# Scaled matrix product of a batch with an added tensor

A Trainium2 kernel in Tile, and a series of changes to it. Each change is traced through the code, then its result is given.

The kernel treats x as 64 row tiles of 128 rows and computes `scale * x @ weight + add_value` with bf16 operands and fp32 accumulation. The sync queue follows `STREAM`, loading x into the 16 tile slots of `xs` and add_value into the 32 slots of `ao`, and storing finished slots. The weight passes through `ao` slots 24 to 31 and is cast into `w_bf` by the vector engine before add_value takes those slots. ScalarE and GpSimd copy x as bf16 into `va`, VectorE transposes it into `xt`, TensorE multiplies into `mm`, and VectorE combines `mm` with `ao` in place. This is ordered by hand-written semaphores, nearly all of it inside one critical block: `x_sem`, `w_sem`, `a_sem`, `by_act`, `by_pool`, `turned`, `casts`, `done`, `made`, `o_sem`, `aside_sem` and `end_sem`.

## The reference

~~~python
import numpy as np
def setup_inputs():
    batch, m, k, n = 16, 512, 1024, 768
    return {
        "x": np.random.randn(batch, m, k).astype(np.float32),
        "weight": np.random.randn(k, n).astype(np.float32),
        "scale": np.float32(0.1),
        "add_value": np.random.randn(batch, m, n).astype(np.float32),
    }
def reference(x: np.ndarray, weight: np.ndarray, scale: float,
              add_value: np.ndarray) -> np.ndarray:
    return (scale * np.matmul(x, weight) + add_value).astype(np.float32)
import numpy as _np_drawn
_drawn = setup_inputs
def setup_inputs():
    _np_drawn.random.seed(67363958)
    return _drawn()
~~~

## The kernel

This version passes the check below.

~~~python
import dataclasses
from contextlib import ExitStack
import concourse.bass as bass
import concourse.tile as tile
from concourse import mybir
from concourse._compat import with_exitstack
P = 128
G = 8
R = 16
X_SLOTS = 16
A_SLOTS = 32
CUT = 512
MM_BUFS = 4
XT_TILES = 4
VA_BUFS = 2
MOVE = 4
AHEAD = 4
HALF_BLOCK, PAST, SYNC_AT = 64, 4, 4
STREAM = [
    ("w", 0, 4), ("w", 4, 4), ("a", 0, 8),
    ("x", 8, 8), ("a", 8, 8), ("x", 16, 8), ("a", 16, 16), ("x", 24, 8),
    ("x", 32, 8), ("a+", 16, 16), ("o", 0, 8), ("o", 9, 6), ("a", 32, 8), ("x", 40, 8),
    ("a", 40, 8), ("x", 48, 8), ("o", 16, 8), ("o", 24, 8), ("a", 48, 8), ("x", 56, 4),
    ("x", 60, 4), ("a", 56, 8), ("o", 32, 16), ("o", 48, 12),
    ("o", 60, 4),
]
FIRST, ENDING = (0, 8), 48
PAIR, TURN_AT = slice(8, 16, 7), 2
BY_POOL = [(122, 6), (0, 98), (98, 24)]
@with_exitstack
def kernel_body(
    ctx: ExitStack,
    tc: tile.TileContext,
    x: bass.AP,
    weight: bass.AP,
    scale: float,
    add_value: bass.AP,
    out: bass.AP,
):
    nc = tc.nc
    bf16 = mybir.dt.bfloat16
    fp32 = mybir.dt.float32
    x_f = x.flatten_outer_dims()
    add_f = add_value.flatten_outer_dims()
    out_f = out.flatten_outer_dims()
    M, K = x_f.shape
    _, N = weight.shape
    T = M // P
    KC = K // (2 * P)
    KJ = 2 * KC
    x_v = x_f.rearrange("(g p t) k -> p g t k", p=P, t=R)
    add_v = add_f.rearrange("(g p t) n -> p g t n", p=P, t=R)
    out_v = out_f.rearrange("(g p t) n -> p g t n", p=P, t=R)
    w_v = weight.rearrange("(c p r) n -> p c (r n)", p=P, r=2)
    def rows(view, s, n):
        assert s // R == (s + n - 1) // R
        return view[:, s // R, s % R:s % R + n, :]
    psum = ctx.enter_context(
        tc.tile_pool(name="psum", bufs=1, space=bass.MemoryType.PSUM))
    xs = nc.alloc_sbuf_tensor("xs", [P, X_SLOTS, K], fp32).ap()
    const = ctx.enter_context(tc.tile_pool(name="const", bufs=1))
    ao = const.tile([P, A_SLOTS, N], fp32, name="ao")
    w_bf = const.tile([P, KJ, N], bf16, name="w_bf")
    va = [const.tile([P, MOVE * KC, 4, 64], bf16, name=f"va{i}") for i in range(VA_BUFS)]
    xt = const.tile([P, XT_TILES, KC, P], fp32, name="xt")
    mm = psum.tile([P, MM_BUFS, 1024], fp32, name="mm")
    end_sem = nc.alloc_semaphore("ending")
    w_sem = [tc.alloc_semaphore(f"w{i}") for i in range(2)]
    x_sem = [tc.alloc_semaphore(f"x{i}") for i in range(X_SLOTS // MOVE)]
    a_sem = tc.alloc_semaphore("a")
    o_sem = [tc.alloc_semaphore(f"o{i}") for i in range(2)]
    aside_sem = tc.alloc_semaphore("aside")
    by_act, by_pool, pool_go, turned, casts, done, made = (
        tc.alloc_semaphore(name)
        for name in ("by_act", "by_pool", "pool_go", "turned", "casts", "done", "made"))
    TURNED = MOVE * VA_BUFS
    MADE = TURNED + 2 + MM_BUFS - 2
    W_AT = A_SLOTS - KJ
    def slot(t):
        return t % A_SLOTS
    def store_pair(eng, p, n):
        assert PAIR.stop <= R and PAIR.stop <= A_SLOTS
        eng.dma_start(out_v[p:p + n, 0, PAIR, :], ao[p:p + n, PAIR, :], single_packet=True).then_inc(aside_sem, 16)
    def sync_engine(eng):
        groups, stores, known = 0, [], {}
        def need(sem, value):
            if known.get(sem, 0) < value:
                eng.wait_ge(sem, value)
                known[sem] = value
        for at, (op, s, n) in enumerate(STREAM):
            if at == SYNC_AT:
                eng.addr_align(HALF_BLOCK, offset=PAST, max_nops=0)
            last = s + n - 1
            if op == "w":
                dst = ao[:, W_AT + s:W_AT + s + n, :].rearrange("p (c r) n -> p c (r n)", r=2)
                move, sem = eng.dma_start(dst, w_v[:, s // 2:(s + n) // 2, :]), w_sem[s // 4]
            elif op == "x":
                k = s % X_SLOTS
                if last >= X_SLOTS:
                    moved = 8 * (last + 1 - X_SLOTS) // MOVE
                    need(by_act, moved)
                    need(by_pool, moved)
                move = eng.dma_start(xs[:, k:k + n, :], rows(x_v, s, n))
                sem = x_sem[k // MOVE]
            elif op == "a":
                if groups:
                    need(a_sem, 16 * groups)
                if last == A_SLOTS - 1:
                    need(casts, KJ)
                if s <= PAIR.start + A_SLOTS <= last:
                    need(aside_sem, 16 * len(BY_POOL))
                if s >= A_SLOTS:
                    i = next(j for j, (a, b) in enumerate(stores) if a <= last - 1 - A_SLOTS < a + b)
                    need(o_sem[i % 2], 16 * (i // 2 + 1))
                move = eng.dma_start(ao[:, slot(s):slot(s) + n, :], rows(add_v, s, n))
                sem = a_sem
                groups += 1
            elif op == "a+":
                need(a_sem, 16 * groups)
                eng.sem_inc(a_sem, 16 * (n // G - 1))
                groups += n // G - 1
                continue
            else:
                i = len(stores)
                if i > 1:
                    need(o_sem[i % 2], 16 * (i // 2))
                need(made, MADE + last + 1)
                move = eng.dma_start(rows(out_v, s, n), ao[:, slot(s):slot(s) + n, :])
                sem = o_sem[i % 2] if s < ENDING else end_sem
                stores.append((s, n))
            move.then_inc(sem, 16)
            if op == "x" and n == 2 * MOVE:
                eng.sem_inc(x_sem[k // MOVE + 1], 16)
    def mover(eng, copy, parity, count, go=None, first=0, turns=T // X_SLOTS):
        if go is None:
            eng.preload_act_table(mybir.ActivationFunctionType.Copy)
        with eng.Fori(16 * (first + 1), 16 * (first + turns) + 1, 16) as i:
            for q in range(X_SLOTS // MOVE):
                eng.wait_ge(x_sem[q], i)
                eng.wait_ge(turned, i + (4 * q - 12) if q < 3 else i)
                if go is not None:
                    eng.sem_inc(go, 1)
                k = MOVE * q
                src = xs[:, k:k + MOVE, :].rearrange("p i (c b k) -> p (i c) b k", b=4, k=64)
                for a in (parity, parity + 2):
                    for b in range(4):
                        copy(va[q % VA_BUFS][32 * b:32 * b + 32, :, a, :],
                             src[32 * a:32 * a + 32, :, b, :]).then_inc(count, 1)
    def vector_engine(eng):
        ao_g = ao.rearrange("p (g t) n -> p g t n", t=G)
        def cast_w(s, n):
            eng.wait_ge(w_sem[s // 4], 16)
            eng.tensor_copy(w_bf[:, s:s + n, :], ao[:, W_AT + s:W_AT + s + n, :]).then_inc(casts, n)
        def turn(move, half, moves=None):
            if half == 0:
                eng.wait_ge(by_act, moves)
                eng.wait_ge(by_pool, moves)
            q = 2 * half * KC
            eng.transpose(
                xt[:, 2 * half:2 * half + 2, :, :].rearrange("p i c m -> p (i c m)"),
                va[move % VA_BUFS][:, q:q + 2 * KC, :, :].bitcast(fp32).rearrange("p c a k -> p (c a k)"),
            ).then_inc(turned, 2)
        def finish(pair, at, products):
            eng.wait_ge(done, products)
            a = ao_g[:, at, 2 * pair:2 * pair + 2, :]
            q = 2 * (pair % 2)
            eng.scalar_tensor_tensor(
                a, mm[:, q:q + 2, 0:N], float(scale), a,
                op0=mybir.AluOpType.mult, op1=mybir.AluOpType.add).then_inc(made, 2)
        def group(i, at, last):
            eng.wait_ge(a_sem, i)
            for p in range(4):
                finish(p, at, i + (4 * p - 12) if p < 3 else i)
                if p < 2 or not last:
                    turn(1 if p < 2 else 0, p % 2, i + 8 if p == 2 else i)
        cast_w(0, 4)
        cast_w(4, 4)
        turn(0, 0, 8)
        turn(0, 1)
        with eng.Fori(16, 2 * T, 16) as i:
            group(i, bass.ds((i // 16 + A_SLOTS // G - 1) % (A_SLOTS // G), 1), False)
        s = slot(T - G) // G
        group(2 * T, slice(s, s + 1), True)
    def product(eng, acc, x_j, w_j, j):
        eng.ldweights(x_j, tile_position=(0, 0))
        for n0, n1 in ((0, CUT), (CUT, N)):
            m = eng.add_instruction(mybir.InstMatmult(
                start_tensor_calc=(j == 0), stop_tensor_calc=(j == KJ - 1),
                tile_size=(P, P), tile_position=(0, 0), ldweights=False,
                name=nc.get_next_instruction_name(), engine=eng.engine,
                ins=[eng.lower_ap(w_j[:, n0:n1]), eng.lower_ap(x_j, for_matmul_weights=True)],
                outs=[eng.lower_ap(acc[:, n0:n1])]))
        return m
    def tensor_engine(eng):
        eng.sem_inc(x_sem[1], 16)
        eng.sem_inc(turned, TURNED)
        eng.sem_inc(made, MADE)
        eng.wait_ge(casts, KJ)
        with eng.Fori(TURNED + 2, TURNED + 2 + T, XT_TILES) as i:
            for q in range(XT_TILES):
                if q % 2 == 0:
                    eng.wait_ge(turned, i + q if q else i)
                    eng.wait_ge(made, i + q if q else i)
                for j in range(KJ):
                    x2 = xt[:, q, j // 2, :].bitcast(bf16).rearrange("p (m r) -> p r m", r=2)
                    m = product(eng, mm[:, q, :], x2[:, j % 2, :], w_bf[:, j, :], j)
                if q % 2:
                    m.then_inc(done, 4)
    for eng in (nc.scalar, nc.vector):
        eng.addr_align(HALF_BLOCK, offset=PAST, max_nops=0)
    s, n = FIRST
    place = dataclasses.replace(xs[:, s:s + n, :], dep_tracking_offset=P * X_SLOTS * K)
    first = nc.sync.dma_start(place, rows(x_v, s, n))
    first.then_inc(x_sem[0], 16)
    tc.no_tile_sem_insts.add(first.ins.name)
    with tc.tile_critical(no_gpsimd_drain=True):
        sync_engine(nc.sync)
        mover(nc.scalar, nc.scalar.copy, 0, by_act)
        mover(nc.gpsimd, nc.gpsimd.tensor_copy, 1, by_pool, pool_go, 0, TURN_AT)
        nc.gpsimd.wait_ge(made, MADE + PAIR.stop)
        for p, n in BY_POOL:
            store_pair(nc.gpsimd, p, n)
        nc.gpsimd.addr_align(HALF_BLOCK, offset=PAST, max_nops=0)
        mover(nc.gpsimd, nc.gpsimd.tensor_copy, 1, by_pool, pool_go, TURN_AT, T // X_SLOTS - TURN_AT)
        vector_engine(nc.vector)
        tensor_engine(nc.tensor)
    ctx.close()
    tc.close()
    tc.compile()
    ending = 16 * sum(op == "o" and s >= ENDING for op, s, n in STREAM)
    nc.sync.wait_ge(end_sem, ending).then_inc(end_sem, -ending)
_INS = ['x', 'weight', 'scale', 'add_value']
_OUTS = [((16, 512, 768), 'float32')]
_NUMBERS = {'scale': 0.10000000149011612}
def kernel(**inputs):
    import numpy as _np
    import concourse.bacc as _bacc
    import concourse.tile as _tile
    from concourse import mybir as _mybir
    from concourse.bass_utils import run_bass_kernel_spmd as _run
    nc = _bacc.Bacc("TRN2", target_bir_lowering=False, num_devices=1)
    arrays, args = {}, []
    for name in _INS:
        if name in _NUMBERS:
            args.append(_NUMBERS[name])
            continue
        a = _np.ascontiguousarray(inputs[name])
        if a.dtype.kind in "iu":
            a = a.astype(_np.int64)
        arrays[f"in_{name}_dram"] = a
        args.append(nc.dram_tensor(f"in_{name}_dram", a.shape, _mybir.dt.from_np(a.dtype), kind="ExternalInput").ap())
    for i, (shape, dtype) in enumerate(_OUTS):
        dt = _mybir.dt.from_np(_np.dtype(dtype))
        args.append(nc.dram_tensor(f"out_{i}_dram", shape, dt, kind="ExternalOutput").ap())
    with _tile.TileContext(nc) as tc:
        kernel_body(tc, *args)
    r = _run(nc, [arrays], core_ids=[0])
    got = tuple(r.results[0][f"out_{i}_dram"] for i in range(len(_OUTS)))
    return got[0]
~~~

## The check

Each version is built for the chip and then run in the instruction-level simulator with its race detector on. The run must end, and the outputs must be finite and agree with the reference within bounds. A version can fail by a data race (a PSUM bank conflict among them), a semaphore race, a deadlock, NaN or inf, wrong values, a read of memory that it has not written, or a refusal by the build. The simulator fills memory that was never written with NaN and refuses most reads of bytes that still belong to an earlier tile. Tile gives a tile its slot at its first write; tiles of one tag take their slots in the order in which the code first writes them, while other ready work may be reordered; a deadlock over slots is found when the kernel is built.

## Change 1, to the kernel above

~~~diff
--- before.py
+++ after.py
@@ -150,7 +150,7 @@
         ao_g = ao.rearrange("p (g t) n -> p g t n", t=G)
         def cast_w(s, n):
             eng.wait_ge(w_sem[s // 4], 16)
-            eng.tensor_copy(w_bf[:, s:s + n, :], ao[:, W_AT + s:W_AT + s + n, :]).then_inc(casts, n)
+            eng.tensor_copy(w_bf[:, s:s + n, :], ao[:, s:s + n, :]).then_inc(casts, n)
         def turn(move, half, moves=None):
             if half == 0:
                 eng.wait_ge(by_act, moves)
~~~

The change makes `cast_w` read its weight rows from `ao[:, s:s + n, :]` in place of `ao[:, W_AT + s:W_AT + s + n, :]`. Two things are to be checked: whether the `ao` slots that `cast_w` reads are those filled by the transfers that raise `w_sem`, and whether every add_value load into the slots that `cast_w` reads is ordered against those reads.

With `W_AT = A_SLOTS - KJ`, which is 32 - 8 = 24, the entries `("w", 0, 4)` and `("w", 4, 4)` write `ao` slots 24 to 27 and 28 to 31 and raise `w_sem[0]` and `w_sem[1]`. `cast_w(0, 4)` waits for `w_sem[0]` at 16 and now reads slots 0 to 3; `cast_w(4, 4)` reads slots 4 to 7. No weight transfer fills any slot that is read.

The first writer of slots 0 to 7 is `("a", 0, 8)`, the third entry of `STREAM`, and it raises `a_sem`. The vector queue first waits on `a_sem` in `group`, after both casts, so nothing orders this load before the reads.

The Trainium skill's page "DMA: Bandwidth & Descriptors" says that each engine consumes its ring's descriptors in order. When `w_sem[0]` reaches 16, the 3 MiB add_value load is queued behind the 1.5 MiB second weight transfer. The first cast therefore reads bytes of `ao` that nothing has written. Filled slots would still hold add_value where the weight belongs.

Verdict: it reads memory that it has not written, or goes out of bounds.

Result: the version read memory that it had not written, or went out of bounds.

~~~text
RuntimeError: Attempt to read data for sbuf tensor ao_61 (id: 7) accessed memory that's uninitialized
~~~

## Change 2, to the kernel above

~~~diff
--- before.py
+++ after.py
@@ -15,9 +15,9 @@
 VA_BUFS = 2
 MOVE = 4
 AHEAD = 4
-HALF_BLOCK, PAST, SYNC_AT = 64, 4, 4
+HALF_BLOCK, PAST, SYNC_AT = 64, 4, 2
 STREAM = [
-    ("w", 0, 4), ("w", 4, 4), ("a", 0, 8),
+    ("a", 0, 8),
     ("x", 8, 8), ("a", 8, 8), ("x", 16, 8), ("a", 16, 16), ("x", 24, 8),
     ("x", 32, 8), ("a+", 16, 16), ("o", 0, 8), ("o", 9, 6), ("a", 32, 8), ("x", 40, 8),
     ("a", 40, 8), ("x", 48, 8), ("o", 16, 8), ("o", 24, 8), ("a", 48, 8), ("x", 56, 4),
@@ -81,6 +81,10 @@
     def store_pair(eng, p, n):
         assert PAIR.stop <= R and PAIR.stop <= A_SLOTS
         eng.dma_start(out_v[p:p + n, 0, PAIR, :], ao[p:p + n, PAIR, :], single_packet=True).then_inc(aside_sem, 16)
+    def load_weight(eng):
+        for s in (0, 4):
+            dst = ao[:, W_AT + s:W_AT + s + 4, :].rearrange("p (c r) n -> p c (r n)", r=2)
+            eng.dma_start(dst, w_v[:, s // 2:s // 2 + 2, :], single_packet=True).then_inc(w_sem[s // 4], 16)
     def sync_engine(eng):
         groups, stores, known = 0, [], {}
         def need(sem, value):
@@ -91,10 +95,7 @@
             if at == SYNC_AT:
                 eng.addr_align(HALF_BLOCK, offset=PAST, max_nops=0)
             last = s + n - 1
-            if op == "w":
-                dst = ao[:, W_AT + s:W_AT + s + n, :].rearrange("p (c r) n -> p c (r n)", r=2)
-                move, sem = eng.dma_start(dst, w_v[:, s // 2:(s + n) // 2, :]), w_sem[s // 4]
-            elif op == "x":
+            if op == "x":
                 k = s % X_SLOTS
                 if last >= X_SLOTS:
                     moved = 8 * (last + 1 - X_SLOTS) // MOVE
@@ -216,6 +217,8 @@
     with tc.tile_critical(no_gpsimd_drain=True):
         sync_engine(nc.sync)
         mover(nc.scalar, nc.scalar.copy, 0, by_act)
+        nc.gpsimd.wait_ge(x_sem[0], 16)
+        load_weight(nc.gpsimd)
         mover(nc.gpsimd, nc.gpsimd.tensor_copy, 1, by_pool, pool_go, 0, TURN_AT)
         nc.gpsimd.wait_ge(made, MADE + PAIR.stop)
         for p, n in BY_POOL:
~~~

The change moves the two weight loads from the sync queue to `load_weight` on the GpSimd queue, behind a wait on `x_sem[0]`, and adjusts `STREAM` and `SYNC_AT`. Two things are to be checked: whether the add_value load into `ao` slots 24 to 31 comes after both weight loads and their casts, and whether the `x_sem[0]` wait is met without any progress that depends on `w_sem`.

`load_weight` fills `ao` slots 24 to 27 and raises `w_sem[0]` by 16, then slots 28 to 31 with `w_sem[1]`. Each `cast_w` waits for its semaphore at 16, reads the same four slots and adds 4 to `casts`. The next writer of these slots is `("a", 16, 16)`. Its `last` is 31, so `need(casts, KJ)` holds it until `casts` is 8, when both loads have landed and both casts are finished. The earlier add_value loads fill slots 0 to 15 only.

`x_sem[0]` gets its first 16 from `first`, issued ahead of the critical block. The next transfer that raises it, `("x", 16, 8)`, needs `by_pool` at 16, and GpSimd adds to `by_pool` only in `mover`, behind `load_weight`. So 16 means that all of `first` has landed, and nothing before it waits on `w_sem`.

GpSimd's first two moves ask `turned` for 4 and 8, and `tensor_engine` supplies 8 at its start. With two entries gone, `SYNC_AT` of 2 still falls on `("a", 8, 8)`.

Verdict: it passes the check.

Result: the version passed the check.

## Change 3, on top of change 2

~~~diff
--- before.py
+++ after.py
@@ -217,7 +217,7 @@
     with tc.tile_critical(no_gpsimd_drain=True):
         sync_engine(nc.sync)
         mover(nc.scalar, nc.scalar.copy, 0, by_act)
-        nc.gpsimd.wait_ge(x_sem[0], 16)
+        nc.gpsimd.wait_ge(x_sem[0], 1)
         load_weight(nc.gpsimd)
         mover(nc.gpsimd, nc.gpsimd.tensor_copy, 1, by_pool, pool_go, 0, TURN_AT)
         nc.gpsimd.wait_ge(made, MADE + PAIR.stop)
~~~

The change lowers the GpSimd queue's wait on `x_sem[0]` in front of `load_weight` from 16 to 1. Two things are to be checked: whether a wait for 1 on `x_sem[0]`, which a transfer raises by 16, is one the race detector accepts, and whether every later GpSimd read of `xs` has its own wait for the full count.

`first` carries eight row tiles over 128 partitions and ends in `first.then_inc(x_sem[0], 16)`. The Trainium skill's page "DMA: Bandwidth & Descriptors" says that such a transfer is split over 16 engines, that each posts its own +1 when its share has landed, and that only the full 16 means all data landed. The next transfer that raises `x_sem[0]`, `("x", 16, 8)`, needs `by_pool` at 16, which GpSimd supplies only after this wait. A value of 1 can therefore come only from part of `first`. `nc.gpsimd.wait_ge(x_sem[0], 1)` passes with up to fifteen shares outstanding, which is a semaphore race.

In `mover`, `eng.wait_ge(x_sem[q], i)` starts with `i` at 16, so the `q` = 0 wait covers all of `first`, including the tiles of `q` = 1. `x_sem[2]` at 16 likewise covers all of `("x", 8, 8)`. Every `xs` read has its full count.

`load_weight` does not touch `xs`, so a chip would not be harmed. The early wait alone breaks the check's rule.

Verdict: it fails with a semaphore race.

Result: the version failed with a semaphore race.

~~~text
SemaphoreRace: Pool (I-192) waits for semaphore $103 x0 >= 1, which can be met part-way through SP (I-69) (incremented it to 16): on hardware the wait may pass before all of it has landed.
~~~

## Change 4, on top of change 2

~~~diff
--- before.py
+++ after.py
@@ -80,7 +80,7 @@
         return t % A_SLOTS
     def store_pair(eng, p, n):
         assert PAIR.stop <= R and PAIR.stop <= A_SLOTS
-        eng.dma_start(out_v[p:p + n, 0, PAIR, :], ao[p:p + n, PAIR, :], single_packet=True).then_inc(aside_sem, 16)
+        eng.dma_start(out_v[p:p + n, 0, PAIR, :], ao[p:p + n, PAIR, :]).then_inc(aside_sem, 16)
     def load_weight(eng):
         for s in (0, 4):
             dst = ao[:, W_AT + s:W_AT + s + 4, :].rearrange("p (c r) n -> p c (r n)", r=2)
@@ -151,7 +151,7 @@
         ao_g = ao.rearrange("p (g t) n -> p g t n", t=G)
         def cast_w(s, n):
             eng.wait_ge(w_sem[s // 4], 16)
-            eng.tensor_copy(w_bf[:, s:s + n, :], ao[:, W_AT + s:W_AT + s + n, :]).then_inc(casts, n)
+            eng.tensor_copy(w_bf[:, s:s + n, :], ao[:, s:s + n, :]).then_inc(casts, n)
         def turn(move, half, moves=None):
             if half == 0:
                 eng.wait_ge(by_act, moves)
~~~

The change drops `single_packet=True` from the transfer in `store_pair` and makes `cast_w` read `ao[:, s:s + n, :]` without the `W_AT` offset. Two things are to be checked: whether `aside_sem` still reaches its full count only after all the `store_pair` transfers have finished with `ao`, and whether the slots that `cast_w` reads are those that `load_weight` fills before raising `w_sem`.

`BY_POOL` has three entries that cover 98, 24 and 6 partitions, 128 in all, and each `store_pair` still ends in `.then_inc(aside_sem, 16)`. Slots 8 and 15 are reloaded by `("a", 40, 8)`, which first needs `aside_sem` at `16 * len(BY_POOL)`, or 48. That is the sum of all three full increments, so this place holds without `single_packet=True`.

`load_weight` fills slots 24 to 31, while `cast_w(0, 4)` now reads slots 0 to 3. Those are written by `("a", 0, 8)`, the first entry of `STREAM`, which raises `a_sem`. The cast waits only for `w_sem[0]`; the vector queue first waits on `a_sem` in `group`, after both casts.

`w_sem[0]` follows from GpSimd's wait on `x_sem[0]`, which covers `first` alone. The sync queue issues the add_value load after `first`, and the Trainium skill's page "DMA: Bandwidth & Descriptors" names the completion semaphore as the ordering that a kernel author has between transfers. The cast's read of `ao` therefore races with that load. The slots also hold add_value instead of the weight, but the race detector objects at the read, before any output is compared.

Verdict: it fails with a data race.

Result: the version failed with a data race.

~~~text
RaceCondition: Single-core race (core 0)
READ(ao_61) without proper synchronization with prior op WRITE(ao_61) that updates a to 16, but this READ only waited on a >= 0. The prior op is SDMA packets on HWDGE queue of SP (qSPDynamicHW) engines 0,1,2,3,4,5,6,7,8,9,10,11,12,13,14,15 (#1 on engine 0).
Prior Instruction I-72 :  SP DMACopy out=[dt.float32@ao_61_set:[[24576, 128], [1, 6144]]] in=[dt.float32@in_add_value_dram_set:[[12288, 128], [1, 6144]]] queue=qSPDynamicHW mode=Copy oob_is_err=True cce_op=AluOpType.bypass single_packet=False ant_dge_precooked=True  update:S[a]+=16
Current Instruction I-314 : DVE TensorCopy out=[dt.bfloat16@w_bf_62_set:[[6144, 128], [1, 3072]]] in=[dt.float32@ao_61_set:[[24576, 128], [1, 3072]]]  update:S[casts]+=4
~~~
